# Start of the paired gate/up and down-projection pipeline: order of the first down-weight sum on GpSimd and of the first operand sums and tile sums on VectorE

A Trainium2 kernel in raw Bass, reviewed for correctness before it was run.

## The reference

~~~python
import jax, jax.numpy as jnp
from jax import lax
import numpy as np
D_MODEL = 1024
BATCH = 1
SEQ = 1024
DEPTH = 1
CHUNK = 64
MIX_WIDTH = D_MODEL
CONV_WIDTH = MIX_WIDTH // 2
CONV_KERNEL = 31
HGRN_WIDTH = MIX_WIDTH - CONV_WIDTH
HGRN_HEAD_DIM = 128
HGRN_HEADS = HGRN_WIDTH // HGRN_HEAD_DIM
IN_WIDTH = 2 * CONV_WIDTH + 4 * HGRN_WIDTH
D_FF = -(-8 * D_MODEL // (3 * 256)) * 256
N_MOD = 6
EPS = 1e-6
kernel_name = "hymba_conformer_hgrn2_adaln_block"
def rms_norm(x, g):
    xf = x.astype(jnp.float32)
    y = xf * lax.rsqrt(jnp.mean(xf * xf, axis=-1, keepdims=True) + EPS)
    return (y * g.astype(jnp.float32)).astype(x.dtype)
def layer_norm(x, g, b):
    xf = x.astype(jnp.float32)
    mu = jnp.mean(xf, axis=-1, keepdims=True)
    var = jnp.mean(jnp.square(xf - mu), axis=-1, keepdims=True)
    y = (xf - mu) * lax.rsqrt(var + EPS)
    return (y * g.astype(jnp.float32) + b.astype(jnp.float32)).astype(x.dtype)
def conformer_conv(val, gate, w, b, ln_g, ln_b):
    u = val * jax.nn.sigmoid(gate)
    y = lax.conv_general_dilated(
        u, w[:, None, :].astype(u.dtype), window_strides=(1,),
        padding=[(CONV_KERNEL - 1, 0)],
        dimension_numbers=('NWC', 'WIO', 'NWC'),
        feature_group_count=u.shape[-1]) + b.astype(u.dtype)
    return jax.nn.silu(layer_norm(y, ln_g, ln_b))
def hgrn2(q_raw, f_raw, i_raw, g_raw, lb, norm_g):
    B, S, _ = q_raw.shape
    n_chunks = S // CHUNK
    f32 = jnp.float32
    q = jax.nn.silu(q_raw.astype(f32))
    z = f_raw.astype(f32)
    lb = lb.astype(f32)
    log_f = jnp.logaddexp(jnp.log(lb), jnp.log1p(-lb) + jax.nn.log_sigmoid(z))
    k = (1.0 - lb) * jax.nn.sigmoid(-z)
    v = i_raw.astype(f32)
    def to_chunks(t):
        return t.reshape(B, n_chunks, CHUNK, HGRN_HEADS, HGRN_HEAD_DIM).transpose(1, 0, 3, 2, 4)
    qc, kc, vc = to_chunks(q), to_chunks(k), to_chunks(v)
    bc = jnp.cumsum(to_chunks(log_f), axis=3)
    mask = jnp.tril(jnp.ones((CHUNK, CHUNK), dtype=bool))[:, :, None]
    def step(state, inp):
        q_, k_, v_, b_ = inp
        rel = jnp.where(mask, b_[:, :, :, None, :] - b_[:, :, None, :, :], -jnp.inf)
        scores = jnp.einsum('bhtsk,bhsk->bhts', jnp.exp(rel) * q_[:, :, :, None, :], k_)
        o = (jnp.einsum('bhts,bhsv->bhtv', scores, v_)
             + jnp.einsum('bhtk,bhkv->bhtv', q_ * jnp.exp(b_), state))
        b_end = b_[:, :, -1:, :]
        state = (jnp.exp(b_end[:, :, 0, :])[..., None] * state
                 + jnp.einsum('bhsk,bhsv->bhkv', k_ * jnp.exp(b_end - b_), v_))
        return state, o
    s0 = jnp.zeros((B, HGRN_HEADS, HGRN_HEAD_DIM, HGRN_HEAD_DIM), f32)
    _, o = lax.scan(step, s0, (qc, kc, vc, bc))
    o = o.transpose(1, 0, 3, 2, 4).reshape(B, S, HGRN_HEADS, HGRN_HEAD_DIM)
    o = rms_norm(o, norm_g).reshape(B, S, HGRN_WIDTH)
    return (o * jax.nn.silu(g_raw.astype(f32))).astype(q_raw.dtype)
def setup_inputs(seed: int = 0) -> dict:
    key = jax.random.key(seed)
    ks = jax.random.split(key, 20)
    nrm = lambda k, shape, s: jax.random.normal(k, shape, jnp.float32) * s
    gain = lambda k, shape: 1.0 + nrm(k, shape, 0.05)
    return {
        "x": nrm(ks[0], (BATCH, SEQ, D_MODEL), 1.0),
        "c": nrm(ks[1], (BATCH, D_MODEL), 1.0),
        "w_ada": nrm(ks[2], (DEPTH, D_MODEL, N_MOD * D_MODEL), D_MODEL ** -0.5),
        "b_ada": nrm(ks[3], (DEPTH, N_MOD * D_MODEL), 0.02),
        "g_pre_mix": gain(ks[4], (DEPTH, D_MODEL)),
        "g_post_mix": gain(ks[5], (DEPTH, D_MODEL)),
        "w_in": nrm(ks[6], (DEPTH, D_MODEL, IN_WIDTH), D_MODEL ** -0.5),
        "conv_w": nrm(ks[7], (DEPTH, CONV_KERNEL, CONV_WIDTH), CONV_KERNEL ** -0.5),
        "conv_b": nrm(ks[8], (DEPTH, CONV_WIDTH), 0.02),
        "conv_ln_g": gain(ks[9], (DEPTH, CONV_WIDTH)),
        "conv_ln_b": nrm(ks[10], (DEPTH, CONV_WIDTH), 0.02),
        "hgrn_lower_bounds": nrm(ks[11], (DEPTH, HGRN_WIDTH), 0.1),
        "hgrn_norm_g": gain(ks[12], (DEPTH, HGRN_HEAD_DIM)),
        "w_out": nrm(ks[13], (DEPTH, MIX_WIDTH, D_MODEL), MIX_WIDTH ** -0.5),
        "g_pre_ffn": gain(ks[14], (DEPTH, D_MODEL)),
        "g_post_ffn": gain(ks[15], (DEPTH, D_MODEL)),
        "w_ffn_in": nrm(ks[16], (DEPTH, D_MODEL, 2 * D_FF), D_MODEL ** -0.5),
        "w_ffn_out": nrm(ks[17], (DEPTH, D_FF, D_MODEL), D_FF ** -0.5),
    }
def reference(x, c, w_ada, b_ada, g_pre_mix, g_post_mix, w_in, conv_w, conv_b,
              conv_ln_g, conv_ln_b, hgrn_lower_bounds, hgrn_norm_g, w_out,
              g_pre_ffn, g_post_ffn, w_ffn_in, w_ffn_out):
    lb_all = jnp.cumsum(jax.nn.softmax(hgrn_lower_bounds.astype(jnp.float32), axis=0), axis=0)
    lb_all = lb_all - lb_all[0:1]
    cond = jax.nn.silu(c)
    splits = [CONV_WIDTH, 2 * CONV_WIDTH,
              2 * CONV_WIDTH + HGRN_WIDTH,
              2 * CONV_WIDTH + 2 * HGRN_WIDTH,
              2 * CONV_WIDTH + 3 * HGRN_WIDTH]
    for l in range(DEPTH):
        mod = cond @ w_ada[l] + b_ada[l]
        sh1, sc1, gt1, sh2, sc2, gt2 = [m[:, None, :] for m in jnp.split(mod, N_MOD, axis=-1)]
        h = rms_norm(x, g_pre_mix[l]) * (1.0 + sc1) + sh1
        zin = h @ w_in[l]
        cv_val, cv_gate, q, f, i, og = jnp.split(zin, splits, axis=-1)
        out_a = conformer_conv(cv_val, cv_gate, conv_w[l], conv_b[l], conv_ln_g[l], conv_ln_b[l])
        out_b = hgrn2(q, f, i, og, lb_all[l], hgrn_norm_g[l])
        mix = jnp.concatenate([out_a, out_b], axis=-1) @ w_out[l]
        x = x + gt1 * rms_norm(mix, g_post_mix[l])
        h2 = rms_norm(x, g_pre_ffn[l]) * (1.0 + sc2) + sh2
        gate, up = jnp.split(h2 @ w_ffn_in[l], 2, axis=-1)
        y = (jax.nn.silu(gate) * up) @ w_ffn_out[l]
        x = x + gt2 * rms_norm(y, g_post_ffn[l])
    return x
_drawn_inputs = setup_inputs
def setup_inputs(seed=0):
    import zlib
    import numpy as np
    out = dict(_drawn_inputs(seed))
    spreads = {}
    factors = {'conv_b': 6.503, 'conv_ln_g': 2.985, 'conv_ln_b': 8.0, 'hgrn_norm_g': 3.073}
    for name, (base, spread) in spreads.items():
        noise = np.random.default_rng([zlib.crc32(name.encode()), seed]).standard_normal(out[name].shape)
        drawn = base * np.exp(spread * noise) if base else spread * noise
        out[name] = __import__('jax').numpy.asarray(drawn.astype(out[name].dtype))
    for name, factor in factors.items():
        out[name] = (out[name] * factor).astype(out[name].dtype)
    return out
~~~

## The kernel before

This version passed the check below.

Parts that the change does not touch are left out, as marked.

~~~python
from contextlib import ExitStack
import concourse.bass as bass
from concourse import mybir
F32 = mybir.dt.float32
F32R = mybir.dt.float32r
BF16 = mybir.dt.bfloat16
I32 = mybir.dt.int32
ALU = mybir.AluOpType
ACT = mybir.ActivationFunctionType
AX_X = mybir.AxisListType.X
ds = bass.ds
P = 128
D = 1024
S = 1024
KT = D // P
TT = S // P
HALF = 512
CHUNK = 64
TAPS = 31
HEADS = 4
CT = 4
FFT = 22
FB = FFT // 2
D_FF = FFT * P
EPS = 1e-6
HALVES = [1, 2, 4, 8, 16, 32, 64]
RAW = 2
WS = 3
N_IN = 6 * 4
N_OUT = KT
ROW_C, ROW_BADA, ROW_GPRE1, ROWS_FIRST, ROW_GPOST1, ROW_GPRE2, ROW_GPOST2 = 0, 8, 56, 64, 64, 72, 80
ROW_CB, ROW_LNG, ROW_LNB, ROW_LB, ROW_NG, ROWS = 88, 92, 96, 100, 104, 105
CONV_KINDS = (("gate", 4), ("val", 0), ("i", 16), ("f", 12), ("q", 8))
CHUNKS = [(kind, t, base + t) for t in range(4) for kind, base in CONV_KINDS] + [("og", t, 20 + t) for t in range(4)]
SLOTS = ["VT", "VT", "DIAG", "DIAG", "S", "M"] + ["S"] * 6 + ["KDT", "KDT", "C", "C", "O", "O", "OT", "OT"]
ACT_SLOTS = ("VT", "KDT", "OT")
PLACES = [0, 1, 4, 5, 7, 9, 10, 13, 16, 19, 22, 25, 27, 28, 30, 31, 33, 34, 38, 39]
PLACES_LAST = [0, 0, 3, 4, 6, 7, 8, 9, 11, 13, 14, 16, 18, 19, 20, 21, 24, 25, 30, 31]
U_AT = 16
ADA_RING = 3
GROUPS = [(0, 0), (1, 0), (0, 1), (1, 1)] + [(kt, half) for kt in range(2, KT) for half in range(2)]
M_SLOT = 5
TAPS_FIRST = [37, 37, 37, 44]
TAPS_EARLY = 26
VEC_LOADS = 9
LAST = [4, 5, 6, 7, 0, 1, 2, 3]
F0 = N_IN + N_OUT
PLAIN = [("G", 0), ("U", 0), ("G", 1), ("U", 1)]
ITEMS = ["a0", "s2", "a1", "s1", "s3", "s4", "b1"]
STEPS = len(ITEMS)
LOADED = ["a0", "b0", "b1", "a1"]
E0 = 2
PAIRS = FB - 1
N_STEPS = 2 * STEPS * PAIRS
A11, S3, A22, A12, S1, S4, S2 = range(7)
OPERAND = [A11, A12, S3, S4, S1, A22, S2]
PRODUCT_OF = [OPERAND.index(n) for n in range(7)]
TILES = 4
DOWN_PLACE = [8, 9, 10, 8, 9, 10, 11]
DOWN_SUM, DOWN_EXTRA = 11, 12
GU_HIGH, DOWN_HIGH = [13, 14, 15], [16, 17]
# ... lines 62 to 72 left out
WEIGHT_PLACES = weight_places()
END_PLACES = [WEIGHT_PLACES[FFT][k] for k in LOADED]
END_HIGH = [8, 9, WEIGHT_PLACES[FFT - 1]["s1"], 10]
# ... lines 76 to 89 left out
def ada_rows(g):
    t, c = divmod(g - 1, 5) if g > 5 else (0, g - 2)
    return [KT * t + 2 * c, KT * t + 2 * c + 1] if t < 4 and 0 <= c < 4 else []
def slots_at(period, piece):
    if period == 0:
# ... lines 95 to 99 left out
A_HEAD = slot_count(ACT_SLOTS, len(SLOTS))
D_HEAD = len(SLOTS) - A_HEAD
def build(nc, t_in, out):
# ... lines 103 to 110 left out
    with ctx:
        def sem(name):
            return ctx.enter_context(nc.semaphore(name))
        def group(specs):
            made = []
            with ExitStack() as place:
                for name, shape, dt in specs:
                    made.append(place.enter_context(nc.sbuf_tensor(name, shape, dt)))
            return made
        def keep(name, shape, dt=F32):
            return ctx.enter_context(nc.sbuf_tensor(name, shape, dt))
# ... lines 122 to 171 left out
        pair = [ctx.enter_context(nc.psum_tensor(f"pair{i}", [P, S], F32)) for i in range(4)]
# ... lines 173 to 239 left out
        t_high = sem("t_high")
        t_ready = sem("t_ready")
        gate_silu = sem("gate_silu")
        conv_u = sem("conv_u")
# ... lines 244 to 287 left out
        OUT_K = [4, 5, 6, 0, 1, 2, 3, 7]
# ... lines 289 to 475 left out
        def _(pool):
# ... lines 477 to 547 left out
                    pool.wait_ge(*of_loaded("b0", e))
                    apart(pool, of_loaded("b1", e))
                    a, op, b = "b0", ALU.add, "b1"
                elif which == "s2":
                    pool.wait_ge(*of_loaded("a0", e))
                    pool.wait_ge(gu_weight_sum, 4 * (e - E0) + 1)
                    a, op, b = "s1", ALU.subtract, "a0"
                elif which == "s3":
                    a, op, b = "a0", ALU.subtract, "b0"
                else:
                    pool.wait_ge(*of_loaded("a1", e))
                    pool.wait_ge(gu_weight_sum, 4 * (e - E0) + 2)
                    a, op, b = "a1", ALU.subtract, "s2"
                if e == E0:
                    pool.wait_ge(w_used, F0 + 2)
                elif which != "s3":
                    pool.wait_ge(gu_done, step_at(e - 1, {"s1": 3, "s2": 4, "s4": 5}[which]) + 1)
                pool.tensor_tensor(weight_full(e, which), weight_full(e, a), weight_full(e, b), op
                                   ).then_inc(gu_weight_sum, 1)
            def gu_low_part(m):
                if m >= N_STEPS:
                    return
                e, s = E0 + m // STEPS, m % STEPS
                at = WEIGHT_PLACES[e][ITEMS[s]]
                pool.wait_ge(gu_high, m + 1)
                pool.tensor_tensor(place_part(at), place_full(at), place_part(GU_HIGH[m % 3]), ALU.subtract
                                   ).then_inc(gu_low, 1)
            def down_low_part(d):
                if d >= 7 * PAIRS:
                    return
                at = DOWN_PLACE[d % 7]
                pool.wait_ge(down_high, d + 1)
                pool.tensor_tensor(place_part(at), place_full(at), place_part(DOWN_HIGH[d % 2]), ALU.subtract
                                   ).then_inc(down_low, 1)
            def down_sums(bk, n):
                total, extra = place_full(DOWN_SUM), place_full(DOWN_EXTRA)
                if n == 0:
                    pool.wait_ge(down_loaded[10], 16 * (bk + 1))
                    apart(pool, (down_loaded[DOWN_EXTRA], 16 * (3 * bk + 1)))
                    i_ = pool.tensor_tensor(place_full(10), place_full(10), extra, ALU.subtract)
                elif n == 2:
                    apart(pool, (down_loaded[DOWN_EXTRA], 16 * (3 * bk + 2)))
                    if bk:
                        pool.wait_ge(down_made, down_at(bk - 1, 6))
                    pool.wait_ge(down_weight_sum, 4 * bk + 1)
                    i_ = pool.tensor_tensor(total, place_full(10), extra, ALU.add)
                elif n == 4:
                    apart(pool, (down_loaded[8], 16 * (2 * bk + 2)))
                    pool.wait_ge(down_made, down_at(bk, 1))
                    pool.wait_ge(down_weight_sum, 4 * bk + 2)
                    i_ = pool.tensor_tensor(place_full(9), place_full(8), total, ALU.subtract)
                else:
                    apart(pool, (down_loaded[DOWN_EXTRA], 16 * (3 * bk + 3)))
                    pool.wait_ge(down_made, down_at(bk, 2))
                    i_ = pool.tensor_tensor(place_full(10), total, extra, ALU.subtract)
                i_.then_inc(down_weight_sum, 1)
            def end_low_part(n):
                pool.wait_ge(end_high, n + 1)
                pool.tensor_tensor(place_part(END_PLACES[n]), place_full(END_PLACES[n]), place_part(END_HIGH[n]),
                                   ALU.subtract).then_inc(end_low, 1)
            def weight_step(e, s):
                m = step_at(e, s)
                bk, n = divmod(m, 2 * STEPS)
                if e + 1 < FFT:
                    if s == 5:
                        gu_sums(e + 1, "s2")
                        gu_sums(e + 1, "s3")
                    if s == 6:
                        gu_sums(e + 1, "s4")
                elif s in (2, 4, 5):
                    for k in {2: (0,), 4: (1, 2), 5: (3,)}[s]:
                        end_low_part(k)
                gu_low_part(m + 2)
                if e + 1 < FFT and s == 4:
                    gu_sums(e + 1, "s1")
                if n in (0, 2, 4, 6):
                    down_sums(bk, n)
                if n % 2 == 0:
                    down_low_part(7 * bk + n // 2 + 1)
            def split_apart(n):
                g = N_IN + n
                split(g, 16 * (g // RAW + 1), None, (wo_hi[:, n - WS, :], wo_lo[:, n - WS, :]))
            pool.wait_ge(pe_slots, HEADS * len(SLOTS))
            pool.wait_ge(act_slots, HEADS * A_HEAD)
            for n in range(WS, N_OUT):
                split_apart(n)
            for g in range(F0, F0 + len(PLAIN)):
                split_plain(g)
            for which in ("s1", "s2", "s3"):
                gu_sums(E0, which)
            gu_low_part(0)
            down_low_part(0)
            gu_sums(E0, "s4")
            gu_low_part(1)
            for e in range(E0, FFT):
                for s in range(STEPS):
                    weight_step(e, s)
            for t in range(TILES):
                pool.wait_ge(down_read, N_STEPS * 2 - TILES + t + 1)
                for i, cols in ((TILES + t, slice(0, HALF)), (t, slice(HALF, D))):
                    pool.tensor_tensor(yt[:, i, cols], yt[:, TILES + t, HALF:D], yt[:, i, cols], ALU.subtract
                                       ).then_inc(combined, 1)
            for n, i in enumerate(LAST[:-2]):
                pool.wait_ge(tail_read, TT + n + 1)
                pool.wait_ge(x1_back[i // 2], 16)
                pool.tensor_tensor(x1[:, i, :], x1[:, i, :], last_tmp[:, n % 2, :], ALU.add).then_inc(tail_done, 1)
        @block.scalar
        def _(act):
            me = Tally(act, act_self)
            def root_mean_square(src, junk, col, which, count):
                me.done(act.activation(junk, src, ACT.Square, accum_out=ss[:, which, col:col + 1]))
                me.wait()
                return act.activation(rs[:, which, col:col + 1], ss[:, which, col:col + 1], ACT.Sqrt,
                                      scale=1.0 / count, bias=EPS)
            a = lambda t, n: t.rearrange("l (r c) -> (l r) c", c=P)
            act.dma_start(rows_a[ROW_C:ROW_C + KT, :], a(t_in["c"], KT)).then_inc(c_loaded, 16)
            act.dma_start(rows_a[ROW_BADA:ROW_BADA + 48, :], a(t_in["b_ada"], 48)).then_inc(first_loaded, 16)
            act.dma_start(rows_a[ROW_GPRE1:ROW_GPRE1 + KT, :], a(t_in["g_pre_mix"], KT)).then_inc(first_loaded, 16)
            for row, name, n in ((ROW_GPOST1, "g_post_mix", 8), (ROW_GPRE2, "g_pre_ffn", 8), (ROW_GPOST2, "g_post_ffn", 8),
                                 (ROW_CB, "conv_b", 4), (ROW_LNG, "conv_ln_g", 4),
                                 (ROW_LNB, "conv_ln_b", 4), (ROW_LB, "hgrn_lower_bounds", 4),
                                 (ROW_NG, "hgrn_norm_g", 1)):
                act.dma_start(rows_a[row:row + n, :], a(t_in[name], n)).then_inc(vec_loaded, 16)
            act.dma_start(rows_b[:, :], t_in["conv_w"].rearrange("l j (t c) -> (l j t) c", c=P)).then_inc(vec_loaded, 16)
            act.wait_ge(c_turned, 1)
            act.activation(cond[:, :], bank(7)[:, 0:KT], ACT.Silu).then_inc(cond_ready, 1)
            def hi_parts(call, full, groups):
                for g in groups:
                    kt, half = turn_group(g)
                    if g % 2:
                        act.wait_ge(turned, 16 * call + g + 1)
                        if g > 1:
                            act.wait_ge(h_ready, 16 * call + g - 1)
                        act.activation(full(g), bank(4 * call + g % 4), ACT.Identity, scale=gs[:, call, kt:kt + 1],
                                       bias=mod[:, 24 * call + kt:24 * call + kt + 1]).then_inc(full_act, 1)
                    act.wait_ge(*modulated(call, g))
                    dst = (ha_hi if kt < 4 else hb_hi)[:, kt % 4, half * HALF:(half + 1) * HALF]
                    act.activation(dst, full(g), ACT.Copy).then_inc(hi_ready, 1)
            def squares(tiles):
                for i in tiles:
                    act.wait_ge(x_loaded[i], 16)
                    root_mean_square(x0[:, i, :], w_hi[:, 2, :], i, 0, D).then_inc(ss_ready, 1)
            def full_and_high(g):
                kt, half = GROUPS[g]
                act.wait_ge(turned, g + 1)
                if g >= 2:
                    act.wait_ge(h_ready, g - 1)
                act.activation(full0[:, g % 2, :], group_bank(g), ACT.Identity, scale=gs[:, 0, kt:kt + 1],
                               bias=mod[:, kt:kt + 1]).then_inc(full0_ready, 1)
                act.wait_ge(full0_ready, g + 1)
                dst = (ha_hi if kt < 4 else hb_hi)[:, kt % 4, half * HALF:(half + 1) * HALF]
                act.activation(dst, full0[:, g % 2, :], ACT.Copy).then_inc(hi_ready, 1)
            squares(range(TT))
            for g in range(16):
                full_and_high(g)
# ... lines 703 to 745 left out
            def product(n):
                t, j = divmod(n, KT)
                act.wait_ge(ada_loaded[n % 2], 16 * (n // 2 + 1))
                if j == 0 and t:
                    act.wait_ge(*slot_done(t - 1, M_SLOT))
                dst = ada[:, n % 2, :] if j else acc[:, :]
                act.activation(dst, ada[:, n % 2, :], ACT.Copy, scale=cond[:, j:j + 1]).then_inc(ada_product, 1)
            def act_slot(t, n):
# ... lines 754 to 761 left out
                elif SLOTS[n] == "O":
                    act.wait_ge(*slot_done(t, n))
                    if half == 0 and t:
                        act.wait_ge(*slot_done(t - 1, 19))
                    for i in range(4):
# ... lines 767 to 802 left out
            for period in range(5):
                for piece in range(0 if period else 16, 40 if period < 4 else 32):
                    c, k = divmod(piece, KT)
                    g = 5 * period + c
                    if k == 0:
                        evacuate(g - 1)
                        if WS <= g + 2 < N_IN:
                            high(g + 2)
                    if period and piece == (U_AT if period < 4 else 12):
                        evacuate_y(period - 1)
                    for n in slots_at(period, piece):
                        act_slot(period - 1, n)
                    if period == 4:
                        ln_step(piece)
                    if k in (4, 6) and ada_rows(g):
                        product(ada_rows(g)[k // 2 - 2])
            def swish(t):
# ... lines 820 to 913 left out
            def operands_behind(e, s):
                bk = e // 2
                if e % 2 == 0:
                    if s == 0 and bk < PAIRS:
                        operand_high(bk, S3, s3_raw, (op_sum, 4 * bk + 1))
                    elif s == 0:
# ... lines 920 to 922 left out
                if s == first:
                    operand_high(bk, S1, u2a, (op_sum, 4 * bk + 2))
                    operand_high(bk, S4, u1, (op_sum, 4 * bk + 4))
                if s == first + 1:
                    operand_high(bk, S2, s3_raw, (op_sum, 4 * bk + 3))
            act.wait_ge(h_ready, 32)
            silu_gate(0)
# ... lines 930 to 942 left out
            for e in range(E0, FFT):
                for s in range(STEPS):
                    m = step_at(e, s)
                    gu_high_part(m + 2)
                    if m % 2 == 0:
                        down_high_part(m // 2 + 1)
                    if e == FFT - 1 and s in (2, 4, 5):
                        for k in {2: (0,), 4: (1, 2), 5: (3,)}[s]:
                            end_high_part(k)
# ... lines 952 to 966 left out
        def _(dve):
# ... lines 968 to 1114 left out
            def taps(period, piece):
                if period < 4 and piece > U_AT:
                    early, per = TAPS_EARLY, TAPS_FIRST[period]
                    a, b = (min(x, 16) * early // 16 + max(x - 16, 0) * (per - early) // 7
# ... lines 1119 to 1225 left out
            for period in range(5):
                for piece in range(0 if period else 16, 40 if period < 4 else 32):
                    if period < 4 and piece == U_AT:
                        gated(period)
                    taps(period, piece)
                    for n in slots_at(period, piece):
                        dve_slot(period - 1, n)
                    if period == 4:
                        ln_step(piece)
                    if period == 4 and 28 <= piece < 31:
                        split_head(piece - 28)
                    if period == 4 and piece == 18:
                        dve.wait_ge(*bank_freed(3, M_SLOT))
                        dve.scalar_tensor_tensor(out=gs[:, 1, :], in0=mod[:, 32:40], scalar=1.0,
# ... lines 1240 to 1281 left out
                    modulate(1, modulated_to, range(4 * (i - 4), 4 * (i - 3)))
                if i != 4:
                    for n in (4, 5) if i == 5 else (i,):
                        next_norm(n)
            def quarter_full(dst, k, half):
                me.done(dve.tensor_tensor(dst, quarter(h_hi, k, half), quarter(h_lo, k, half), ALU.add))
            modulate(1, modulated_to, range(8, 12))
            quarter_full(quarter_sum(2), 1, 0)
            modulate(1, modulated_to, range(12, 16))
            def conv_product(e):
                dve.wait_ge(gate_silu, e + 1)
                dve.wait_ge(w_used, chunk_at("U", e) + 1)
                for dst, cols in ((u2[e], slice(HALF, S)), (u1, slice(0, HALF))):
                    dve.tensor_tensor(dst[:, :], gate[:, cols], gu_pair(e, 1)[:, cols], ALU.mult).then_inc(conv_u, 1)
            def operand_low(bk, n, src):
                dve.wait_ge(op_high, 7 * bk + n + 1)
                dve.tensor_tensor(op_lo[:, n, :], src[:, :], op_hi[:, n, :], ALU.subtract).then_inc(op_ready, 1)
            def operand_sum(e, n):
                bk = e // 2
                if n == S3:
                    dve.wait_ge(*u1_ready(e))
                    if bk:
                        dve.wait_ge(*operand_at(bk - 1, S2))
                    i_ = dve.tensor_tensor(s3_raw[:, :], u1[:, :], u2a[:, :], ALU.subtract)
                elif n == S1:
                    dve.wait_ge(*u2_ready(e))
                    dve.wait_ge(*operand_at(bk, S3))
                    i_ = dve.tensor_tensor(u2a[:, :], u2a[:, :], u2b[:, :], ALU.add)
                elif n == S2:
                    i_ = dve.tensor_tensor(s3_raw[:, :], u2b[:, :], s3_raw[:, :], ALU.subtract)
                else:
                    dve.wait_ge(op_sum, 4 * bk + 3)
                    dve.wait_ge(*operand_at(bk, A12))
                    i_ = dve.tensor_tensor(u1[:, :], s3_raw[:, :], u1[:, :], ALU.subtract)
                i_.then_inc(op_sum, 1)
            def difference(dst, a, b):
                dve.tensor_tensor(dst, a, b, ALU.subtract).then_inc(t_full, 1)
            def token_low(count, lo, full, hi):
                dve.wait_ge(t_high, count)
                dve.tensor_tensor(lo, full, hi, ALU.subtract).then_inc(t_ready, 1)
            def gu_op(e, n, dst, in0, in1, op):
                dve.tensor_tensor(dst, in0, in1, op).then_inc(gu_sum, 1)
            def gu_step(e, s):
                v = u2[e % 2][:, :]
                if s in (1, 3, 4, 5, 6):
                    dve.wait_ge(gu_done, step_at(e, s) + 1)
                if s == 1:
                    dve.wait_ge(*of_act(e, 1))
                    gu_op(e, 1, p_sum, p_sum, beta(e), ALU.add)
                if s == 3:
                    dve.wait_ge(*of_sum(e, 1))
                    if e % 2 == 0:
                        dve.wait_ge(*operand_at(e // 2 - 1, S1))
                    gu_op(e, 2, v, p_sum, gamma, ALU.add)
                if s == 4:
                    dve.wait_ge(*of_sum(e, 2))
                    gu_op(e, 3, v, v, delta, ALU.add)
                if s == 5:
                    gu_op(e, 4, gamma, p_sum, gamma, ALU.add)
                if s == 6:
                    dve.wait_ge(*(operand_at(e // 2, S3) if e % 2 else operand_at(e // 2 - 1, S4)))
                    gu_op(e, 6, u1[:, :], p_sum, delta, ALU.add)
                    dve.wait_ge(*of_act(e, 2))
                    dve.wait_ge(*of_sum(e, 6))
                    gu_op(e, 7, u1[:, :], u1[:, :], alpha(e), ALU.mult)
            def gated_second(e):
                v = u2[e % 2][:, :]
                dve.wait_ge(*of_act(e, 3))
                gu_op(e, 5, v, v, gamma, ALU.mult)
            def tile_sum(k):
                d, t = divmod(k, TILES)
                bk, q = divmod(d, 7)
                made = {1: yt[:, t, 0:HALF], 3: yt[:, t, HALF:D], 5: yt[:, TILES + t, 0:HALF]}
                dst = made[q] if q in made else yt[:, TILES + t, HALF:D]
                dve.wait_ge(down_made, k + 1)
                if bk == 0 and q in (0, 1, 3, 5):
                    i_ = dve.tensor_copy(dst, bank(4 + t))
                else:
                    i_ = dve.tensor_tensor(dst, dst, bank(4 + t), ALU.add)
                i_.then_inc(down_read, 1)
            def tile_sums(m):
                tile_sum(2 * m)
                tile_sum(2 * m + 1)
            def operands_behind(e, s):
                bk = e // 2
                if e % 2 == 0:
                    if s == 0:
                        operand_low(bk, A11, u1)
                        operand_low(bk, S3, s3_raw if bk < PAIRS else u2a)
                    return
                if e < E0:
                    if s == 1:
                        operand_sum(e, S1)
                        operand_sum(e, S2)
                        operand_sum(e, S4)
                    if s == 2:
                        operand_low(bk, S1, u2a)
                    if s == 3:
                        operand_low(bk, S4, u1)
                    if s == 4:
                        operand_low(bk, S2, s3_raw)
                    return
                if s == 0:
                    operand_low(bk, A12, u1)
                    operand_sum(e, S4)
                if s == 1:
                    operand_low(bk, S1, u2a)
                if s == 2:
                    operand_low(bk, S4, u1)
            dve.wait_ge(h_ready, 32)
            quarter_full(quarter_sum(3), 0, 0)
            conv_product(0)
            operand_low(0, A11, u1)
            operand_sum(0, S3)
            operand_low(0, S3, s3_raw)
            me.wait()
            difference(quarter_sum(3), quarter_sum(0), quarter_sum(3))
            difference(quarter_sum(0), quarter_sum(1), quarter_sum(0))
            dve.wait_ge(t_full, 1)
            difference(quarter_sum(1), quarter_sum(1), quarter_sum(3))
            dve.wait_ge(x1_stored, 16 * TT)
            dve.wait_ge(turned, 32)
            token_low(1, t_lo[:, 0, :, :], quarter_sum(1), t_hi[:, 0, :, :])
            dve.wait_ge(t_full, 3)
            difference(t_lo_f[:, 2, :, :], quarter_sum(2), quarter_sum(1))
            conv_product(1)
            operand_low(0, A12, u1)
            token_low(3, quarter(h_lo, 0, 1), quarter_sum(3), quarter(h_hi, 0, 1))
            for e in range(E0, FFT):
                for s in range(STEPS):
                    m = step_at(e, s)
                    if s == 6 and e % 2:
                        if e < FFT - 1:
                            operand_sum(e, S1)
                            operand_sum(e, S2)
                        operand_low(e // 2, A22, u2b)
                    gu_step(e, s)
                    if s == 6 and e % 2 == 0 and e // 2 < PAIRS:
                        operand_sum(e, S3)
                    operands_behind(e - 1, s)
                    tile_sums(m)
                    if s == 5:
                        gated_second(e)
                    if s == 2 and e % 2 == 0 and e > E0:
                        operand_low(e // 2 - 1, S2, s3_raw)
                    if (e, s) == (E0, 0):
                        operand_low(0, A22, u2b)
                        token_low(2, t_lo[:, 1, :, :], quarter_sum(0), t_hi[:, 1, :, :])
                    if (e, s) == (E0, 2):
                        token_low(4, t_lo[:, 2, :, :], t_lo_f[:, 2, :, :], t_hi[:, 2, :, :])
            operand_low(PAIRS, A12, u1)
            dve.wait_ge(ggb_pe, 2)
            def end_add(n):
                i = LAST[n]
                dve.wait_ge(end_made, n + 1)
                dve.wait_ge(combined, 2 * (n % TILES + 1))
                dve.tensor_tensor(yt[:, i, :], yt[:, i, :], pair[2 + n % 2][:, :], ALU.add).then_inc(end_added, 1)
            def fused(n):
                i = LAST[n]
                dve.wait_ge(end_added, n + 1)
                me.done(dve.tensor_tensor(pair[2 + n % 2][:, :], yt[:, i, :], pair[1][:, :], ALU.mult))
            def fused_end(n, parts):
                i = LAST[n]
                dve.wait_ge(tail_ss, TT + n + 1)
                me.done(dve.reciprocal(rs[:, 1, i:i + 1], rs[:, 1, i:i + 1]))
                me.wait()
                dve.wait_ge(x1_back[i // 2], 16)
                for cols in parts:
                    dve.scalar_tensor_tensor(out=x1[:, i, cols], in0=pair[2 + n % 2][:, cols], scalar=rs[:, 1, i:i + 1],
                                             in1=x1[:, i, cols], op0=ALU.mult, op1=ALU.add).then_inc(last_done, 1)
            for n in range(TT):
                end_add(n)
                if 0 < n < TT - 1:
                    if n >= 3:
                        dve.wait_ge(tail_done, TT + n - 2)
                    scaled_product(LAST[n - 1], yt[:, LAST[n - 1], :], last_tmp[:, (n - 1) % 2, :], TT + n, pair[1])
                if n == TT - 2:
                    fused(n)
            fused_end(TT - 2, [slice(0, D)])
            fused(TT - 1)
            fused_end(TT - 1, [slice(0, HALF), slice(HALF, D)])
        @block.tensor
        def _(pe):
            pe.wait_ge(consts_ready, 2)
            pe.wait_ge(c_loaded, 16)
            pe.transpose(bank(7)[:, 0:KT], rows_a[0:KT, :], ident[0:KT, 0:KT]).then_inc(c_turned, 1)
            pe.wait_ge(first_loaded, 32)
            pe.wait_ge(cond_ready, 1)
            pe.transpose(bank(7)[:, 0:ROWS_FIRST], rows_a[0:ROWS_FIRST, :], ident[0:ROWS_FIRST, 0:ROWS_FIRST]
                         ).then_inc(vec_turned, 1)
            def column_sums(src, dst, tiles):
                for n in range(tiles):
                    i_ = pe.matmul(dst[:, n:n + 1], src[:, n * P:(n + 1) * P], ones[:, 0:1], start=True, stop=True)
                return i_
            def turn_tiles(call, src, groups):
                for g in groups:
                    kt, half = turn_group(g)
                    if g >= 4:
                        pe.wait_ge(*modulated(call, g - 4))
                    for i in range(4):
                        tile = 4 * half + i
                        pe.wait_ge(xs_ready, TT * call + tile + 1)
                        i_ = pe.transpose(bank(4 * call + g % 4)[:, i * P:(i + 1) * P],
                                          src[:, tile % src.shape[1], kt * P:(kt + 1) * P], ident[:, :])
                    i_.then_inc(turned, 1)
            def mod_sums(kt):
                pe.wait_ge(acc_ready, kt // 2 + 1)
                if kt >= 2:
                    pe.wait_ge(full0_ready, 2 * kt - 3)
                for s_ in range(2):
                    first = s_ * 2 * P + kt % 2 * P
                    i_ = pe.matmul(bank(4 + 2 * (kt % 2))[:, s_:s_ + 1], acc0[:, kt // 2 % 2, 0, first:first + P],
                                   ones[:, 0:1], start=True, stop=True)
                i_.then_inc(mod0_summed, 1)
            def turn_x(g):
                kt, half = GROUPS[g]
                if half == 0:
# ... lines 1499 to 1506 left out
            def project_group(g):
# ... lines 1508 to 1512 left out
                for n in range(2):
                    if g == 0:
                        pe.wait_ge(w_split, n + 1)
                    for s_, (a, b) in enumerate([(w_hi, hi), (w_hi, lo), (w_lo, hi)]):
                        i_ = pe.matmul(pair[n][:, cols], a[:, n, w], b[:, kt % 4, cols], start=kt == 0 and s_ == 0,
                                       stop=kt == KT - 1 and s_ == 2)
                    if g == 2 * KT - 1:
                        i_.then_inc(w_used, 1)
# ... lines 1521 to 1539 left out
            for g in range(4, 16):
                project_group(g)
                if g % 2 == 0 and g // 2 + 2 < KT:
                    mod_sums(g // 2 + 2)
                if g + 3 < 16:
                    turn_x(g + 3)
            def split_product(dst, slot, w_cols, x_hi, x_lo, first, last):
                wh, wl = w_hi[:, slot, w_cols], w_lo[:, slot, w_cols]
                steps = [(wh, x_hi), (wh, x_lo), (wl, x_hi)]
                for s_, (w, x) in enumerate(steps):
                    for half in range(2):
                        cols = slice(half * HALF, (half + 1) * HALF)
                        i_ = pe.matmul(dst[:, cols], w, x[:, cols], start=first and s_ == 0, stop=last and s_ == 2)
                return i_
            def project(dst, slot):
# ... lines 1555 to 1619 left out
            for period in range(5):
                for piece in range(0 if period else 16, 40 if period < 4 else 32):
# ... lines 1622 to 1633 left out
                    if n == KT - 1:
                        i_.then_inc(w_used, 1)
                    elif g == N_IN - 1 and n == 3:
                        i_.then_inc(hb_free, 1)
                    for n in slots_at(period, piece):
# ... lines 1639 to 1646 left out
            def token_product(dst, x_hi, x_lo, wh, wl, first, last):
                for s_, (x, w) in enumerate([(x_hi, wh), (x_hi, wl), (x_lo, wh)]):
                    for half in range(2):
                        cols = slice(half * HALF, (half + 1) * HALF)
                        i_ = pe.matmul(dst[:, cols], x, w[:, cols], start=first and s_ == 0, stop=last and s_ == 2)
                return i_
            def out_tile(i, steps):
# ... lines 1654 to 1693 left out
            def project_part(dst, slot, kt, half):
# ... lines 1695 to 1698 left out
                for s_, (a, x) in enumerate([(wh, hi), (wh, lo), (wl, hi)]):
                    i_ = pe.matmul(dst[:, cols], a, x[:, kt % 4, cols], start=kt == 0 and s_ == 0,
                                   stop=kt == KT - 1 and s_ == 2)
                return i_
            def gate_up(e):
# ... lines 1704 to 1707 left out
            def gu_product(e, s):
# ... lines 1709 to 1716 left out
                if (e, s) == (E0, 0):
                    pe.wait_ge(gate_silu, 1)
                    pe.wait_ge(conv_u, 2)
                if s == 1 and e > E0:
                    pe.wait_ge(*of_sum(e - 1, 7))
                if s == 2:
# ... lines 1723 to 1725 left out
                if s == 6:
                    pe.wait_ge(*of_sum(e, 3))
                if e == E0 and s in (1, 3, 4, 6):
                    pe.wait_ge(t_ready, {1: 1, 3: 2, 4: 3, 6: 4}[s])
                for n in range(4):
                    w = slice(n * P, (n + 1) * P)
                    for s_, (a, x) in enumerate([(wh, x_hi), (wh, x_lo), (wl, x_hi)]):
                        i_ = pe.matmul(dst, a[:, w], x[:, n, :], start=s in (0, 1, 3, 4) and n == 0 and s_ == 0,
                                       stop=n == 3 and s_ == 2, skip_group_check=True)
                i_.then_inc(gu_done, 1)
            def down_tile(k):
# ... lines 1737 to 1749 left out
                for s_, (x, w) in enumerate([(hi, wh), (hi, wl), (lo, wh)]):
                    i_ = pe.matmul(bank(4 + t), x, w, start=q % 2 == 0 and s_ == 0, stop=s_ == 2, skip_group_check=True)
                i_.then_inc(down_made, 1)
            def end_tile(m):
# ... lines 1754 to 1764 left out
                for n, at in enumerate((S3, A22) if i >= TILES else (A11, A12)):
                    hi, lo = op_hi[:, at, tokens], op_lo[:, at, tokens]
                    for s_ in range(3):
                        for half in range(2):
# ... lines 1769 to 1771 left out
                            i_ = pe.matmul(pair[2 + m % 2][:, half * HALF:(half + 1) * HALF], x, w,
                                           start=n == 0 and s_ == 0, stop=n == 1 and s_ == 2)
                i_.then_inc(end_made, 1)
            pe.wait_ge(w_split, F0 + 1)
# ... lines 1776 to 1804 left out
_SHAPES = [("x", (1, S, D)), ("c", (1, D)), ("w_ada", (1, D, 6 * D)), ("b_ada", (1, 6 * D)), ("g_pre_mix", (1, D)),
# ... lines 1806 to 1809 left out
def kernel(**inputs):
# ... lines 1811 to 1815 left out
    for name, shape in _SHAPES:
# ... lines 1817 to 1819 left out
        t_in[name] = nc.dram_tensor(f"in_{name}", a.shape, mybir.dt.from_np(a.dtype), kind="ExternalInput").ap()
    out = nc.dram_tensor("out", (1, S, D), F32, kind="ExternalOutput").ap()
# ... lines 1822 to 1825 left out
~~~

## The change

The change reorders work at the start of the steady loop so that neither engine holds back what PE needs first. GpSimd postpones the first down-weight combination from step 0 to the end of step 1, behind the low parts that the next products need. VectorE drains the second pair of down tiles before it forms the operand sums S1, S2 and S4 of the first pair. Those sums used to provide an ordering ahead of tile 2, so an explicit wait on `t_ready` now stands there.

~~~diff
--- before.py
+++ after.py
@@ -619,12 +619,14 @@
                         end_low_part(k)
                 gu_low_part(m + 2)
                 if e + 1 < FFT and s == 4:
                     gu_sums(e + 1, "s1")
-                if n in (0, 2, 4, 6):
+                if n in (0, 2, 4, 6) and m:
                     down_sums(bk, n)
                 if n % 2 == 0:
                     down_low_part(7 * bk + n // 2 + 1)
+                if m == 1:
+                    down_sums(0, 0)
             def split_apart(n):
                 g = N_IN + n
                 split(g, 16 * (g // RAW + 1), None, (wo_hi[:, n - WS, :], wo_lo[:, n - WS, :]))
             pool.wait_ge(pe_slots, HEADS * len(SLOTS))
@@ -1353,8 +1355,10 @@
                 bk, q = divmod(d, 7)
                 made = {1: yt[:, t, 0:HALF], 3: yt[:, t, HALF:D], 5: yt[:, TILES + t, 0:HALF]}
                 dst = made[q] if q in made else yt[:, TILES + t, HALF:D]
                 dve.wait_ge(down_made, k + 1)
+                if k == 2:
+                    dve.wait_ge(t_ready, 2)
                 if bk == 0 and q in (0, 1, 3, 5):
                     i_ = dve.tensor_copy(dst, bank(4 + t))
                 else:
                     i_ = dve.tensor_tensor(dst, dst, bank(4 + t), ALU.add)
@@ -1369,12 +1373,8 @@
                         operand_low(bk, A11, u1)
                         operand_low(bk, S3, s3_raw if bk < PAIRS else u2a)
                     return
                 if e < E0:
-                    if s == 1:
-                        operand_sum(e, S1)
-                        operand_sum(e, S2)
-                        operand_sum(e, S4)
                     if s == 2:
                         operand_low(bk, S1, u2a)
                     if s == 3:
                         operand_low(bk, S4, u1)
@@ -1419,8 +1419,11 @@
                     if s == 6 and e % 2 == 0 and e // 2 < PAIRS:
                         operand_sum(e, S3)
                     operands_behind(e - 1, s)
                     tile_sums(m)
+                    if (e, s) == (E0, 1):
+                        for n in (S1, S2, S4):
+                            operand_sum(1, n)
                     if s == 5:
                         gated_second(e)
                     if s == 2 and e % 2 == 0 and e > E0:
                         operand_low(e // 2 - 1, S2, s3_raw)
~~~

## The check

The check is the build for the chip, then a run in the instruction-level simulator with its race detector on. The run must end, and the outputs must be finite and agree with the reference within bounds. The ways it can end:

A. it passes
B. a data race: two accesses to the same memory (SBUF, PSUM or DRAM) that nothing orders, a PSUM bank conflict among them
C. a semaphore race: a wait that different increments can meet, or an increment or clear that is not ordered with a wait and can change what the wait sees
D. deadlock or hang: instructions wait on each other for ever, whether the build finds the cycle, the simulator stops, or the run times out
E. NaN or inf turns up in an output or on the way
F. wrong values: finite, but they differ from the reference by more than the check allows
G. a read of memory that was never written or still holds another tile's data, or an access out of bounds
H. the build refuses the kernel: no space, an operand or instruction that the hardware rules do not allow, or a check of the builder such as low-precision accumulation
I. the chip stops the program with an error

## The review, before the run

The declarations of `yt` and `quarter_sum`, the sync engine's load order and PE's main loop are not shown. Those parts are inferred from the visible waits.

**VectorE: tile sums 2 and 3 ahead of the operand sums (highest risk).**
- For k = 2 and 3, d = 0 and q = 0, so the destinations are `yt[:, 6, HALF:D]` and `yt[:, 7, HALF:D]`.
- `yt` takes 32 KiB per partition. Four `quarter_sum` blocks of 2048 fp32 take the same, so an overlay with block n on tiles 2n and 2n+1 is likely. Tiles 6 and 7 would then be `quarter_sum(3)`.
- The last reader of that block is `token_low(3, quarter(h_lo, 0, 1), quarter_sum(3), ...)`, just before the loop.
- Before the change, `dve.wait_ge(op_sum, 4 * bk + 3)` inside S4 ordered that read ahead of tile 2. That wait now comes later.
- The replacement is `dve.wait_ge(t_ready, 2)`. The increments of `t_ready` all come from VectorE in program order: `token_low(1)` gives 1, `token_low(3)` gives 2, `token_low(2)` at (E0,0) gives 3. The value 2 therefore covers `token_low(3)`.
- ScalarE's read of `quarter_sum(3)` for its high part is covered by `wait_ge(t_high, 3)` in that same `token_low`.
- If `quarter_sum(0)` lay on tiles 6 and 7 instead, the value would have to be 3. That is the doubtful point.

**Later tiles.**
- k = 4 writes `yt[:, 0, 0:HALF]` at (E0,2). `token_low(2)` reads `quarter_sum(0)` at (E0,0).
- S4's wait for `op_sum` 3 still stands at (E0,1), behind that read, so it still orders the two.
- k = 10 adds onto what k = 2 wrote. PE's reuse of bank 6 for tile 10 should lie behind the `down_read` of tile 6, so the copy is complete.

**Operand sums.**
- The calls are still `operand_sum(1, n)` in the order S1, S2, S4, with bk = 0. `op_sum` again reaches 2, 3, 4, as ScalarE's `operand_high` expects.
- The consumers `operand_low(0, S1, u2a)`, S4 and S2 remain at steps 2, 3 and 4. No `op_ready` increment moves.
- Reuse of `u2a` and `u1` by e = 2 keeps its waits on `operand_at(0, S1)` and `operand_at(0, S4)`.

**Cycles through PE and ScalarE.**
- The sums now wait for `down_made` 4. Tiles 0 to 3 need operand A11 and down weight 0.
- The product at (E0,1) needs `t_ready` 1 and the low part made before the loop. Neither needs `op_sum`.
- `of_act(E0, 1)` must already come before ScalarE's wait on the sums, because VectorE waited for it ahead of those sums in the passing version.

**GpSimd: the first down sum.**
- It still runs exactly once. `and m` drops it at m = 0, and `m == 1` issues it with (0, 0). It stays ahead of `down_sums(0, 2)` at m = 2, so the `down_weight_sum` counts are unchanged.
- It touches places 10 and 12. `down_low_part(1)` uses place 9 and a high place, and `gu_low_part(3)` uses gate/up places, so swapping their order creates no hazard.
- Place 10 is first needed for d = 2. ScalarE calls `down_high_part(2)` at m = 2 and GpSimd calls `down_low_part(2)` at m = 2, behind the sum.
- New prerequisites are `down_high` 2 and `gu_high` 4. ScalarE issues `gu_high_part(3)` first at m = 1. Its ring slot should need only the product of step 0.
- The second load into place 12 is issued later. `down_sums(0, 2)` waits for `16 * 2` on its semaphore, so this costs time only.
- A hang would need place 9's first load to sit behind that second load in a queue. Place 9 feeds d = 1 directly, so an earlier load is the natural order.

**Numerics, shapes and build.** Operands, dtypes, PSUM banks and accumulation flags are unchanged. Each sum sees the same inputs. Every tile copy still waits for its own `down_made`.

Least trusted place: the value 2 in `dve.wait_ge(t_ready, 2)`, because it rests on an overlay that is not shown.

Chances: A 85%, B 7%, C 1%, D 4%, E 0.5%, F 1%, G 1%, H 0.5%, I 0%.

Forecast: A.

## The result

The version passed the check.

## An earlier try

An earlier version of this change failed with a data race:

~~~text
RaceCondition: Single-core race (core 0)
WRITE(yt) without proper synchronization with prior op READ(yt) which is DVE instruction #592, but this WRITE is only synchronized with DVE instructions through #590.
Prior Instruction I-4839 : DVE TensorTensor wait:S[t_high]>=3 out=[dt.float32r@ha_lo_set+512:[[4096, 128], [1024, 4], [1, 512]]] in=[dt.float32@yt_set+6144:[[8192, 128], [1, 2048]], dt.float32r@ha_hi_set+512:[[4096, 128], [1024, 4], [1, 512]]] op=AluOpType.subtract  update:S[t_ready]++1
Current Instruction I-4852 : DVE TensorCopy wait:S[down_made]>=3 out=[dt.float32@yt_set+6656:[[8192, 128], [1, 512]]] in=[dt.float32@pair3_set:[[1024, 128], [1, 512]]]  update:S[down_read]++1
~~~

From that version to this one:

~~~diff
--- before.py
+++ after.py
@@ -1350,18 +1350,20 @@
                 v = u2[e % 2][:, :]
                 dve.wait_ge(*of_act(e, 3))
                 gu_op(e, 5, v, v, gamma, ALU.mult)
             def tile_sum(k):
                 d, t = divmod(k, TILES)
                 bk, q = divmod(d, 7)
                 made = {1: yt[:, t, 0:HALF], 3: yt[:, t, HALF:D], 5: yt[:, TILES + t, 0:HALF]}
                 dst = made[q] if q in made else yt[:, TILES + t, HALF:D]
                 dve.wait_ge(down_made, k + 1)
+                if k == 2:
+                    dve.wait_ge(t_ready, 2)
                 if bk == 0 and q in (0, 1, 3, 5):
                     i_ = dve.tensor_copy(dst, bank(4 + t))
                 else:
                     i_ = dve.tensor_tensor(dst, dst, bank(4 + t), ALU.add)
                 i_.then_inc(down_read, 1)
             def tile_sums(m):
                 tile_sum(2 * m)
                 tile_sum(2 * m + 1)
             def operands_behind(e, s):
~~~

## Which parts matter

Each of these was run through the same check:

- the change without its part at lines 623 to 623 (from `if n in (0, 2, 4, 6):`) of the kernel before: failed with a data race ("RaceCondition: Single-core race (core 0) / READ(w_lo_f) without proper synchronization with prior op WRITE(w_lo_f) which is Pool instruction #115, but this READ is only synchronized with Pool instructions through #110. / Prior Instruction I-1005 :  PL TensorTensor out=[dt.float32@w_lo_f_set+2048:[[3072, 128], [1, 512]]] in=[dt.float32@w_lo_f_set+2048:[[3072, 128], [1, 512]], dt.float32@w_hi_f_set+2560:[[3072, 128], [1, 512]]] op=AluOpType.subtract  update:S[down_weight_sum]++1")
- the change without its part at lines 627 to 627 (from `def split_apart(n):`) of the kernel before: deadlocked ("DeadlockException: Deadlock detected! / simulate(): machine quiescent with 9 timeline(s) still parked — deadlock: /   core 0 I-1009: parked on SemWait { wait: SyncWait { sync_type: semaphore, id: 202, ant_name: Some("down_loaded12"), wait_mode: sem_ge_imm, wait_value: Some(32), wait_reg: None }, receive_overhead_ns: 8 }")
- the change without its part at lines 1357 to 1357 (from `if bk == 0 and q in (0, 1, 3, 5):`) of the kernel before: failed with a data race ("RaceCondition: Single-core race (core 0) / WRITE(yt) without proper synchronization with prior op READ(yt) which is DVE instruction #592, but this WRITE is only synchronized with DVE instructions through #590. / Prior Instruction I-4839 : DVE TensorTensor wait:S[t_high]>=3 out=[dt.float32r@ha_lo_set+512:[[4096, 128], [1024, 4], [1, 512]]] in=[dt.float32@yt_set+6144:[[8192, 128], [1, 2048]], dt.float32r@ha_hi_set+512:[[4096, 128], [1024, 4], [1, 512]]] op=AluOpType.subtract  update:S[t_ready]++1")

## Why

**Tiles 2 and 3 on VectorE.** This was the riskiest move, and the runs with and without the new wait decide it.
- The moved loop `for n in (S1, S2, S4): operand_sum(1, n)` holds `dve.wait_ge(op_sum, 4 * bk + 3)` inside S4. That wait used to stand ahead of `tile_sums(m)` at (E0, 1) and now stands behind it.
- The earlier try and the run without the part at line 1357 are the same code, and both report the same race.
- The prior read waits for `t_high` 3 and updates `t_ready`, so it is `token_low(3, quarter(h_lo, 0, 1), quarter_sum(3), ...)`. It reads 2048 elements of `yt` from 6144, which are rows 6 and 7 of 1024.
- The write waits for `down_made` 3, so k = 2. It starts at 6656 = 6 * 1024 + 512, which is `yt[:, 6, HALF:D]`. It falls inside the range read.
- Program order on VectorE did not count as an ordering here.

**Why the value 2 is enough.** Every visible `t_ready` increment comes from VectorE. `token_low(1, ...)` gives 1, `token_low(3, ...)` gives 2, and `token_low(2, ...)` at (E0, 0) gives 3. `dve.wait_ge(t_ready, 2)` therefore covers the read of `quarter_sum(3)`. It cannot block for ever, since its producer comes earlier in the same queue. Tile 3 follows that wait on the same engine. A value of 1 would not name the right increment (not run).

**Tile 4 and later.** `token_low(2, ...)` reads `quarter_sum(0)` at (E0, 0) and is beyond `t_ready` 2. S4's wait for `op_sum` 3 still stands at (E0, 1), ahead of tile 4 at (E0, 2). This version passed without a further wait there.

**The first down-weight sum on GpSimd.** It must run exactly once and before `down_sums(0, 2)`. `if n in (0, 2, 4, 6) and m:` skips it at m = 0, and `if m == 1: down_sums(0, 0)` issues it one step later. Each half was left out in a run.
- With the old condition kept, the sum stands at m = 0 and again at m = 1. The run failed with a race on `w_lo_f`. The prior write has the form of the n = 0 branch: output and first input are the same place, subtracted, with `down_weight_sum` incremented. A second pass reads place 10 with no wait on the first pass's write, which fits the report. The reading instruction is not printed. The extra increment would also have moved the `down_weight_sum` counts by one (not run separately).
- With the new call left out, the sum is never issued. In code order `down_sums(0, 0)` would come at m = 1. The waiter, `apart(pool, (down_loaded[DOWN_EXTRA], 16 * (3 * bk + 2)))` in `down_sums(0, 2)`, comes at m = 2. With bk = 0 it asks for 32, the value in the deadlock text. The likely chain is that the second load into place 12 waits until the first sum has read that place. The loader's code is left out above, so that link is inferred.

**Not settled.** The order of the loader's queue around places 9 and 12 is known only through the pass. Moving the operand sums was not run by itself. Whether the new order saves time is not shown.

## On a chip

The pass does not show whether the reordering saves time on a chip: the Trainium skill's SBUF page says a VectorE instruction with two SBUF inputs contends with a GpSimd instruction that reads SBUF, and both moved groups are of those kinds. Nothing shown tells whether the race found on `yt` would have given wrong bytes on silicon, since the skill's VectorE page measures same-engine reads after writes, while this was a write after a read.

## The review in hindsight

The forecast was right. The deciding step was to ask what the moved operand sums had ordered besides their own operands. The review found `dve.wait_ge(op_sum, 4 * bk + 3)` inside S4, saw that tile 2 had lost it, and counted `t_ready` increments in VectorE's order to show that 2 covers `token_low(3)`.

The overlay of `quarter_sum(3)` on tiles 6 and 7 was inferred from sizes and marked as the doubtful point. The earlier try's offsets 6144 and 6656 confirm it.

On GpSimd, "It still runs exactly once" was the right test: leaving out either half gave a race or a deadlock. The remark that the second load into place 12 is issued later also points at the semaphore on which the deadlocked run parked. No real flaw shows.

## What to carry to other kernels

When a block of work moves, list every wait inside it and ask which later accesses leaned on that wait, including accesses to other buffers. Here a wait inside S4 had ordered a write to `yt` that shares memory with `quarter_sum(3)`, and program order on one engine did not satisfy the race detector. When one call moves to another trip, check that the old place is switched off and the new one switched on: running it twice raced, and leaving it out deadlocked.
